# A change to a kernel

A Trainium2 kernel in Tile for eight cores. Each change is traced through the code before it is run; then its result is given, and at the end why.

## The inputs

From the reference program:

~~~python
D_MODEL = 2048
BATCH = 1
SEQ = 256
DEPTH = 2
D_A = D_MODEL // 2
A_HEAD = 128
A_HEADS = D_A // A_HEAD
A_CHUNK = 128
D_B = D_MODEL // 2
B_GROUPS = 4
B_GROUP = D_B // B_GROUPS
B_WINDOWS = (2, 4, 8, 16)
D_C = D_MODEL
C_HEAD = 128
C_HEADS = D_C // C_HEAD
C_CHUNK = 64
D_FF = 5632
CONV_W = 3
N_EVEN = (DEPTH + 1) // 2
N_ODD = DEPTH // 2
ALPHA = (2 * DEPTH) ** 0.25
BETA = (8 * DEPTH) ** -0.25
LN_EPS = 1e-5
kernel_name = 'hybrid_gmlp_pool_hgrn2_convffn_deepnorm'
_first_inputs = setup_float32
_narrow_inputs = setup_float32
~~~

The reference program's inputs, by name, type and shape, before any split over the cores:

~~~text
x: bfloat16 [1, 256, 2048]
ev_w_in: bfloat16 [1, 2048, 3072]
ev_ln_v_g: bfloat16 [1, 1024]
ev_ln_v_b: bfloat16 [1, 1024]
ev_w_s: bfloat16 [1, 8, 128, 128]
ev_b_s: bfloat16 [1, 8, 128]
ev_w_pool: bfloat16 [1, 4, 256, 256]
ev_pool_scale: bfloat16 [1, 1024]
ev_w_out: bfloat16 [1, 2048, 2048]
od_w_in: bfloat16 [1, 2048, 8192]
od_norm_g: bfloat16 [1, 2048]
od_w_out: bfloat16 [1, 2048, 2048]
lb_param: bfloat16 [2, 2048]
ffn_w_up: bfloat16 [2, 2048, 11264]
ffn_conv_w: bfloat16 [2, 3, 11264]
ffn_conv_b: bfloat16 [2, 11264]
ffn_w_down: bfloat16 [2, 5632, 2048]
ln1_g: bfloat16 [2, 2048]
ln1_b: bfloat16 [2, 2048]
ln2_g: bfloat16 [2, 2048]
ln2_b: bfloat16 [2, 2048]
~~~

## The kernel

This version passes the check below. Parts that the changes do not touch are left out, as marked.

~~~python
import numpy as np
import ml_dtypes
import concourse.bass as bass
import concourse.tile as tile
import concourse.bass_isa as bass_isa
from concourse import mybir
from concourse.masks import make_identity
BF = mybir.dt.bfloat16
F32 = mybir.dt.float32
I32 = mybir.dt.int32
ALU = mybir.AluOpType
AF = mybir.ActivationFunctionType
AX = mybir.AxisListType
ET = mybir.EngineType
ALL = ("core_a", "core_b", "hbm")
T = 256
D = 2048
FF = 5632
FC = FF // 8
KT = D // 128
EPS = 1e-5
ALPHA = 4 ** 0.25
MAGIC = float(0x5F3759DF)
RB, RC, RS = 3.334403111768857, 4.997372851347683, 2.662969228817982
def input_shard_spec():
    return {
        "ev_w_out": (None, ALL, None),
        "od_norm_g": (None, ALL),
        "od_w_out": (None, ALL, None),
        "lb_param": (None, ALL),
        "ffn_w_down": (None, ALL, None),
    }
# ... lines 33 to 48 left out
def kernel(tc, ins, outs):
# ... lines 50 to 57 left out
    with es:
# ... lines 59 to 64 left out
        HT = range(2)
        xg = [act.tile([128, 8, 256], BF, name=f"xg{h}") for h in HT]
        recv = [act.tile([128, 8, 256], BF, name=f"recv{h}") for h in HT]
        send = [act.tile([128, 8, KT, 16], BF, name=f"send{h}") for h in HT]
        stg = act.tile([128, 8, 4], F32, name="stg")
        xres = [act.tile([128, KT, 16], F32, name=f"xres{h}") for h in HT]
# ... lines 71 to 77 left out
        queue = []
        last = {}
        def pump(n, after=None):
            for _ in range(n):
                if queue:
                    queue.pop(0)(after)
                    after = None
        def wdma(out_ap, in_ap, depth=2):
            queue.append(lambda after: wdma_now(out_ap, in_ap, depth, after))
        def wdma_now(out_ap, in_ap, depth=2, after=None):
            d = nc.sync.dma_start(out=out_ap, in_=in_ap)
            if after is not None:
                tc.add_manual_dep(d.ins, after.ins.name, sync, reason="an exchange first")
            if depth and len(chain) >= depth:
                tc.add_manual_dep(d.ins, chain[-depth].ins.name, sync, reason="few loads in flight")
            chain.append(d)
            for _ in range(1 if "up" in last else 2):
                if small:
                    small.pop(0)()
            return d
        ev = es.enter_context(ExitStack())
        evp = ev.enter_context(tc.sbuf_pool(name="evp", bufs=1))
        zb = cst.tile([128, 512], BF, name="zb")
        nc.vector.memset(zb[:], 0.0)
        def keep_warm(n):
            p = ps.tile([128, 512], F32, tag="out", bufs=2, name="p_warm")
            for _ in range(n):
                nc.tensor.matmul(p[:], zb[:, 0:128], zb[:], start=True, stop=True)
        keep_warm(8)
        warm = cst.tile([128, 1], F32, name="warm")
# ... lines 108 to 110 left out
        for h in HT:
            t = evp.tile([128, D], BF, name=f"xs{h}")
# ... lines 113 to 116 left out
        w2 = evp.tile([128, KT, 256], BF, name="w2")
        w1 = evp.tile([128, KT, 256], BF, name="w1")
        def ev_in(t, base, kq, n=8):
            return nc.sync.dma_start(
                out=t[:, n * kq:n * kq + n, :],
                in_=ins["ev_w_in"][0][128 * n * kq:128 * n * (kq + 1), bass.ds(base, 256)]
                .rearrange("(k p) c -> p k c", p=128))
        for kh in range(2):
            ev_in(w2, pid * 256 + 1024, kh)
        wsr = evp.tile([128, 2, 128], BF, name="wsr")
        band = evp.tile([128, 3, 128], BF, name="band")
        pscol = evp.tile([128, 2], BF, name="pscol")
        vgb = evp.tile([128, 2, 256], BF, name="vgb")
        rcnt = evp.tile([128, 19], F32, name="rcnt")
# ... lines 131 to 138 left out
        rows1 = evp.tile([128, 128], BF, name="rows1")
# ... lines 140 to 147 left out
        wpool = evp.tile([128, 2, 256], BF, name="wpool")
        nc.sync.dma_start(out=wpool[:], in_=ins["ev_w_pool"][0][bass.ds(p4, 1)]
                          .rearrange("o (k p) d -> p (o k) d", p=128))
        bsr = evp.tile([128, 256], BF, name="bsr")
        rone = evp.tile([128, 128], BF, name="rone")
# ... lines 153 to 156 left out
        rows2 = evp.tile([128, 128], BF, name="rows2")
        nc.vector.memset(rows2[:], 0.0)
        cw, cb = ins["ffn_conv_w"], ins["ffn_conv_b"]
        CWROW, CBROW = {}, {}
# ... lines 161 to 176 left out
        ngb = cst.tile([128, 256], BF, name="ngb")
        small.append(lambda: nc.sync.dma_start(out=ngb[:], in_=ins["od_norm_g"][:, :].broadcast_to([128, 256])))
        brow = cst.tile([128, 256], BF, name="brow")
# ... lines 180 to 182 left out
        ta = wgt.tile([128, KT, 768], BF, name="ta")
        tb = wgt.tile([128, KT, 640], BF, name="tb")
        wdn = wgt.tile([128, 6, D], BF, name="wdn")
# ... lines 186 to 198 left out
        def load_down(l):
            w = ins["ffn_w_down"][l]
            nq = 2 + 2 * l
            for q in range(nq):
                c = slice(D // nq * q, D // nq * (q + 1))
                wdma(wdn[:, 0:2, c], w[0:256, c].rearrange("(k p) c -> p k c", p=128), depth=3 + l)
                wdma(wdn[64:128, 5, c], w[256:320, c], depth=3 + l)
                wdma(wdn[:, 2:5, c], w[320:704, c].rearrange("(k p) c -> p k c", p=128), depth=3 + l)
        ident = cst.tile([128, 128], BF, name="ident")
        make_identity(nc, ident[:])
        upper = cst.tile([128, 128], BF, name="upper")
# ... lines 210 to 212 left out
        bmask = cst.tile([128, 128], BF, name="bmask")
        nc.vector.tensor_copy(out=bmask[:], in_=upper[:])
        nc.vector.memset(bmask[0:64, 64:128], 0.0)
        zeros = cst.tile([128, 64], F32, name="zeros")
        nc.vector.memset(zeros[:], 0.0)
        actT = [act.tile([128, 6, 128], BF, name=f"actT{h}") for h in HT]
        for h in HT:
            nc.gpsimd.memset(actT[h][0:64, 5, :], 0.0)
        hs = act.tile([128, 11, 2 + T], F32, name="hs")
        nc.vector.memset(hs[:, :, 0:2], 0.0)
        wpar = cst.tile([128, 1], F32, name="wpar")
# ... lines 224 to 226 left out
        def newton(x, tag):
            n = x.shape[-1]
            yi = tmp.tile([128, n], I32, name="nw_i" + tag)
# ... lines 230 to 233 left out
            t = tmp.tile([128, n], F32, name="nw_t" + tag)
# ... lines 235 to 238 left out
            q = tmp.tile([128, n], F32, name="nw_q" + tag)
            nc.vector.scalar_tensor_tensor(out=q[:], in0=t[:], scalar=-RB, in1=t[:], op0=ALU.add, op1=ALU.mult)
            yield
            z = tmp.tile([128, n], F32, name="nw_z" + tag)
            nc.vector.scalar_tensor_tensor(out=z[:], in0=q[:], scalar=RC, in1=y, op0=ALU.add, op1=ALU.mult)
            return z
        def drain(g):
            while True:
                try:
                    next(g)
                except StopIteration as e:
                    return e.value
        def steps(gen, n):
            for _ in range(n):
                next(gen, None)
        def drive(main, side, n):
            while True:
                try:
                    next(main)
                except StopIteration as e:
                    return e.value
                for _ in range(n):
                    next(side, None)
        def bc_t(col):
            return col.rearrange("p (c o) -> p c o", o=1).broadcast_to([128, KT, 16])
        def bc_c(row):
            return row.rearrange("p (o t) -> p o t", o=1).broadcast_to([128, KT, 16])
        def reduce_scatter(h):
            sem = next(sem_iter)
            n = cc.remote_dma_broadcast_einops(
                recv[h][:], send[h][:].rearrange("p s c t -> p s (c t)"), remote_sem=sem,
                rearrange="R p S f -> S p R f")
            cc.wait_inc(sem, n, acquire=[recv[h][:]])
        def layer_norm(h, gcol, bcol, pe, rows=False, stat=False, late=False):
            r = recv[h]
            s = tmp.tile([128, KT, 16], F32, name="ln_s", bufs=2)
            sf = s[:].rearrange("p c t -> p (c t)")
            xf = xres[h][:].rearrange("p c t -> p (c t)")
            if pe:
                part = ps.tile([128, 256], F32, tag="m", name="p_ln")
                n = 6 if stat else 8
                for k in range(n):
                    last["sum"] = nc.tensor.matmul(part[:], ident[:], r[:, k, :], start=(k == 0), stop=(k == n - 1))
                if stat:
                    for k in (6, 7):
# ... lines 284 to 286 left out
            else:
                t1 = tmp.tile([128, 4, 256], BF, name="ln_t1", bufs=1)
                nc.vector.tensor_tensor(out=t1[:], in0=r[:, 0:4, :], in1=r[:, 4:8, :], op=ALU.add)
                yield
                t2 = tmp.tile([128, 2, 256], F32, name="ln_t2", bufs=1)
# ... lines 292 to 299 left out
            sq = tmp.tile([128, KT, 16], F32, name="ln_sq", bufs=2)
            m2 = tmp.tile([128, 16], F32, name="ln_m2")
            st = tmp.tile([128, 32], F32, name="ln_st")
            ar = tmp.tile([128, 32], F32, name="ln_ar")
            if pe:
                nc.scalar.activation(sq[:], s[:], AF.Square)
            last["red"] = nc.vector.tensor_reduce(out=st[:, 0:16], in_=s[:].rearrange("p c t -> p t c"), axis=AX.X, op=ALU.add)
            nc.gpsimd.partition_all_reduce(ar[:, 0:16], st[:, 0:16], 128, bass_isa.ReduceOp.add)
            yield
# ... lines 309 to 314 left out
            mt = tmp.tile([128, 16], F32, name="ln_mv")
# ... lines 316 to 319 left out
            d = tmp.tile([128, KT, 16], F32, name="ln_d", bufs=2)
# ... lines 321 to 323 left out
            var = tmp.tile([128, 16], F32, name="ln_var")
# ... lines 325 to 342 left out
            if rows:
                xb = tmp.tile([128, 2, 16, 8], BF, name="ln_xr")
# ... lines 345 to 352 left out
            xb = tmp.tile([128, KT, 16], BF, name="ln_xb")
            last["xb", h] = nc.vector.tensor_tensor(out=xb[:], in0=d[:], in1=bc_t(bcol), op=ALU.add)
            yield
            return xb, d
        def all_gather(h, xb):
            sem = next(sem_iter)
            n = cc.remote_dma_broadcast_einops(
                xg[h][:], xb, remote_sem=sem, repeat="R p f -> S p R f")
            cc.wait_inc(sem, n, acquire=[xg[h][:]])
        def proj_out(h, lhs, rhs, nk, evac="av", late=(), early=3):
            tiles = {}
            units = ((0, 4), (4, 4), (8, 4), (12, 2), (14, 2))
            def mm(q, ks, first, last_):
                c0, n = units[q]
                if first:
                    if late and q == 3 and early > 3:
                        tiles[q] = ps.tile([128, 4, 128], F32, tag="up", name="p_out")
                    elif q == 2:
                        tiles[q] = ps.tile([128, 4, 128], F32, tag="m", name="p_out")
                    else:
                        tiles[q] = ps.tile([128, 4, 128], F32, tag="out", bufs=2, name="p_out")
# ... lines 374 to 383 left out
            for q, (c0, n) in enumerate(units):
# ... lines 385 to 390 left out
                if evac[q % len(evac)] == "a":
                    last["out", h] = nc.scalar.copy(out=dst, in_=src)
                else:
                    last["out", h] = nc.vector.tensor_copy(out=dst, in_=src)
                yield
            reduce_scatter(h)
        def post(which, l, h, alone=False, stat=False, late=False):
            xb, d = yield from layer_norm(h, ln_col(which, 0, l), ln_col(which, 1, l), alone, stat=stat, late=late)
            all_gather(h, xb[:].rearrange("p c t -> p (c t)"))
            yield
            last["ln", h] = nc.vector.tensor_tensor(out=xres[h][:], in0=d[:], in1=bc_t(ln_col(which, 1, l)), op=ALU.add)
        xT = [evp.tile([128, KT, 128], BF, name=f"xT{h}") for h in HT]
        for h in HT:
            for q in range(2):
                p = ps.tile([128, 8, 128], BF, tag="up", name="p_t")
# ... lines 406 to 412 left out
        vst = evp.tile([128, 2, 2], F32, name="vst")
        vg, xbs = [], []
        pv = [ps.tile([128, 256], F32, tag="m", name=f"p_v{h}") for h in HT]
# ... lines 416 to 419 left out
        g16 = evp.tile([128, 256], F32, name="g16")
        for h in HT:
            g = evp.tile([128, 256], F32, name=f"vg{h}")
            nc.scalar.activation(g[:], pv[h][:], AF.Gelu_apprx_tanh, accum_out=vst[:, h, 0:1])
            q = evp.tile([128, 256], F32, name="vsq")
            stat = nc.scalar.activation(q[:], g[:], AF.Square, accum_out=vst[:, h, 1:2])
            vg.append(g)
            t = evp.tile([128, 256], BF, name=f"xbs{h}")
            nc.vector.tensor_copy(out=t[:], in_=pv[h][:])
            xbs.append(t)
            if h == 0:
                nc.vector.tensor_scalar(out=g16[:], in0=vgb[:, 0, :], scalar1=role[:, 0:1], scalar2=32 / RS,
                                        op0=ALU.mult, op1=ALU.mult)
                psc = evp.tile([128, 2], F32, name="psc")
                nc.vector.tensor_scalar(out=psc[:], in0=pscol[:], scalar1=role[:, 1:2], scalar2=None, op0=ALU.mult)
                vb1 = evp.tile([128, 256], BF, name="vb1")
                nc.vector.tensor_scalar(out=vb1[:], in0=vgb[:, 1, :], scalar1=role[:, 0:1], scalar2=None, op0=ALU.mult)
            nc.vector.tensor_tensor(out=g[:], in0=g[:], in1=g16[:], op=ALU.mult)
        wout = evp.tile([128, 2, D], BF, name="wout")
# ... lines 439 to 442 left out
        xown = evp.tile([32, D], BF, name="xown")
# ... lines 444 to 448 left out
        pu = [ps.tile([128, 2, 128], F32, tag="m", name=f"p_u{h}") for h in HT]
        def u_part(kh, h, j):
            for k in range(8 * kh, 8 * kh + 8):
                nc.tensor.matmul(pu[h][:, j, :], w1[:, k, 128 * j:128 * j + 128], xT[h][:, k, :],
                                 start=(k == 0 and j == 0), stop=(k == KT - 1 and j == 1))
        u_part(0, 0, 0)
        u_part(0, 0, 1)
        wsT = evp.tile([128, 2, 128], BF, name="wsT")
        p = ps.tile([128, 2, 128], BF, tag="out", bufs=2, name="p_ws")
# ... lines 458 to 462 left out
        pT = [evp.tile([128, 2, 128], BF, name=f"pT{h}") for h in HT]
        for h in HT:
            p = ps.tile([128, 2, 128], F32, tag="up", name="p_pool")
# ... lines 466 to 480 left out
        ug = [evp.tile([128, 2, 128], F32, name=f"ug{h}") for h in HT]
        def u_gelu(h):
            g = ug[h]
            nc.scalar.activation(g[:], pu[h][:], AF.Gelu_apprx_tanh)
            nc.scalar.activation(g[:, 0, :], g[:, 0, :], AF.Identity, bias=psc[:, 0:1], scale=role[:, 0:1])
        def u_rest(h):
            g = ug[h]
            nc.vector.tensor_scalar(out=g[:, 1, :], in0=g[:, 1, :], scalar1=role[:, 0:1], scalar2=psc[:, 1:2],
                                    op0=ALU.mult, op1=ALU.add)
# ... lines 490 to 492 left out
        u_part(1, 0, 1)
        u_gelu(0)
        pg = [ps.tile([128, 2, 128], F32, tag="up", name=f"p_gate{h}") for h in HT]
        def pool_part(h):
            for i in range(2):
                for j in range(2):
                    nc.tensor.matmul(pg[h][:, i, :], wpool[:, j, 128 * i:128 * i + 128], pT[h][:, j, :],
                                     start=(i == 0 and j == 0), stop=False)
                nc.tensor.matmul(pg[h][:, i, :], rone[:], bsr[:, 128 * i:128 * i + 128], start=False, stop=False)
        pool_part(0)
        vs = evp.tile([128, 2, 2], F32, name="vs")
        nc.vector.tensor_reduce(out=vs[:].rearrange("p h s -> p (h s)"),
                                in_=stg[:, 0:4, :].rearrange("p r f -> p f r"), axis=AX.X, op=ALU.add)
        vvar = evp.tile([128, 2], F32, name="vvar")
        nc.vector.scalar_tensor_tensor(out=vvar[:], in0=vs[:, :, 0], scalar=1.0 / 1024, in1=vs[:, :, 0],
                                       op0=ALU.mult, op1=ALU.mult)
        nvm = evp.tile([128, 2], F32, name="nvm")
        nc.vector.tensor_scalar(out=nvm[:], in0=vs[:, :, 0], scalar1=-1.0 / 1024, scalar2=None, op0=ALU.mult)
        nc.vector.scalar_tensor_tensor(out=vvar[:], in0=vs[:, :, 1], scalar=1024 * EPS, in1=vvar[:],
                                       op0=ALU.add, op1=ALU.subtract)
        ng = newton(vvar[:], "v")
        def v_center(h):
            nc.vector.scalar_tensor_tensor(out=vg[h][:], in0=g16[:], scalar=nvm[:, h:h + 1], in1=vg[h][:],
                                           op0=ALU.mult, op1=ALU.add)
        next(ng)
        next(ng)
        v_center(0)
        vr = drain(ng)
        ys = []
        ys = [evp.tile([128, 2, 128], BF, name=f"y0{h}") for h in HT]
        def v_norm(h):
            vb = evp.tile([128, 256], BF, name=f"vnb{h}")
            nc.vector.scalar_tensor_tensor(out=vb[:], in0=vg[h][:], scalar=vr[:, h:h + 1], in1=vb1[:],
                                           op0=ALU.mult, op1=ALU.add)
            return vb
        def gate(h, vb):
            for j in range(2):
                nc.tensor.matmul(pg[h][:, j, :], vb[:, 128 * j:128 * j + 128], wsT[:, j, :], start=False, stop=(j == 1))
        def mix(h):
            nc.vector.tensor_tensor(out=ys[h][:], in0=pg[h][:], in1=ug[h][:], op=ALU.mult)
        def mix_out(h):
            return proj_out(h, lambda k, c: wout[:, k, 128 * c:128 * c + 128], lambda k: ys[h][:, k, :], 2,
                            "avava" if h else "vaaav")
        u_part(1, 1, 0)
        gate(0, v_norm(0))
        u_rest(0)
        mix(0)
        v_center(1)
        vnb1 = v_norm(1)
        u_part(1, 1, 1)
        u_gelu(1)
        mo = mix_out(0)
        steps(mo, 2)
        pool_part(1)
        gate(1, vnb1)
        u_rest(1)
        mix(1)
        drain(mo)
        p = ps.tile([128, KT, 32], BF, tag="m", name="p_own")
        for ct in range(KT):
            nc.tensor.transpose(p[:, ct, :], xown[:, 128 * ct:128 * ct + 128], ident[0:32, 0:32])
        for h in HT:
            nc.scalar.copy(out=xres[h][:], in_=p[:, :, 16 * h:16 * h + 16])
        drain(mix_out(1))
        lcols = cst.tile([128, 128], F32, name="lcols")
        p = ps.tile([128, 128], BF, tag="up", name="p_col")
        nc.tensor.transpose(p[:], rows1[:], ident[:])
        for b in range(2):
            nc.scalar.activation(lcols[:].rearrange("p (w b c) -> p w b c", w=2, b=2)[:, :, b, :],
                                 p[:].rearrange("p (w b c) -> p w b c", w=2, b=2)[:, :, b, :],
                                 AF.Copy, scale=1.0 if b else D ** 0.5 / RS)
        load_up(0)
        load_down(0)
        pump(3)
        last["up"] = True
        pump(1, last["out", 0])
        def conv_col(l, j, i, t):
            if i == 2:
                at = 80 + l * 3 + j if j < 3 else 86 + l
            else:
                at, nt = (CWROW if j < 3 else CBROW)[0 if t < 2 else 2]
                at += ((l * 3 + j if j < 3 else l) * 2 + i) * nt + (t if t < 2 else t - 2)
            return c2[:, at:at + 1]
        def ln_col(which, b, l):
            at = ((which - 1) * 2 + b) * 32 + l * 16
            return lcols[:, at:at + 16]
        c2 = cst.tile([128, 128], F32, name="c2")
        def param_cols():
            p = ps.tile([128, 128], BF, tag="up", name="p_col")
            nc.tensor.transpose(p[:], rows2[:], ident[:])
            nc.scalar.copy(out=c2[:], in_=p[:])
        def merge(a, b, na, nb):
            live = [a, b]
            while live:
                for g, n in ((a, na), (b, nb)):
                    for _ in range(n):
                        if g in live:
                            try:
                                next(g)
                            except StopIteration:
                                live.remove(g)
        pa, pb = post(1, 0, 0, True, True), post(1, 0, 1, True)
        steps(pa, 1)
        pump(4, last["sum"])
        while small:
            small.pop(0)()
        steps(pa, 10)
        nc.scalar.activation(warm[:], warm[:], AF.Silu)
        steps(pb, 1)
        steps(pa, 2)
        steps(pb, 1)
        pump(2, last["red"])
        drain(pb)
        drain(pa)
        pump(1, last["ln", 0])
        pump(100)
        keep_warm(10)
        param_cols()
        ev.close()
        odt = es.enter_context(tc.sbuf_pool(name="odt", bufs=1, reuse_waits="tile"))
        odp = es.enter_context(tc.sbuf_pool(name="odp", bufs=1, reuse_waits="tile"))
        def xrhs(h, k):
            return xg[h][:, :, 16 * k:16 * k + 16]
        def up_lhs(i, t):
            if i == 2:
                return lambda k: ta[:, k, 256:384]
            if (i == 0) == (t < 2):
                o = 128 * t if i == 0 else 384 + 128 * (t - 2)
                return lambda k: ta[:, k, o:o + 128]
            o = 128 * t if i == 1 else 256 + 128 * (t - 2)
            return lambda k: tb[:, k, o:o + 128]
        def up_conv(l, h, t, p, kinds, tail=None):
            o = 2 + 128 * h
            s0 = 2 * t if t < 5 else 10
            lo, n = min(i % 2 for i in kinds), len(kinds)
            nc.scalar.copy(out=hs[:, s0 + lo:s0 + lo + n, o:o + 128], in_=p[:, lo:lo + n, :])
            av = {}
            for i in kinds:
                av[i % 2] = tmp.tile([128, 128], F32, name=f"cv{i}", bufs=4)
                nc.scalar.activation(av[i % 2][:], p[:, i % 2, :], AF.Identity, bias=conv_col(l, 3, i, t),
                                     scale=conv_col(l, 2, i, t))
            for k, sh in ((1, 1), (0, 2)):
                for i in kinds:
                    a = av[i % 2]
                    nc.vector.scalar_tensor_tensor(out=a[:], in0=hs[:, s0 + i % 2, o - sh:o - sh + 128],
                                                   scalar=conv_col(l, k, i, t), in1=a[:], op0=ALU.mult, op1=ALU.add)
                if k and tail:
                    tail()
                if k and last.get("hook"):
                    last.pop("hook")()
            return av
        def ffn_up(l, h, pairs, split_at=()):
            tail = None
            for t in pairs:
                kinds = (0, 1) if t < 2 else (1, 0) if t < 5 else (2,)
                split = t in split_at or (t == pairs[-1] and t < 5)
                av = {}
                for part in ([(i,) for i in kinds] if split else [kinds]):
                    p = ps.tile([128, 2, 128], F32, tag="up", name="p_up")
                    for i in part:
                        w = up_lhs(i, t)
                        for k in range(KT):
                            nc.tensor.matmul(p[:, i % 2, :], w(k), xrhs(h, k), start=(k == 0), stop=(k == KT - 1))
                    yield
                    av.update(up_conv(l, h, t, p, part, tail))
                    tail = None
                    if part[-1] == kinds[-1]:
                        def tail(t=t, av=av, parts=(0, 1), keep={}):
                            if 0 in parts:
                                keep[t] = tmp.tile([128, 128], F32, name="sa")
                            sa = keep[t]
                            if t < 5:
                                if 0 in parts:
                                    nc.scalar.activation(sa[:], av[0][:], AF.Silu)
                                if 1 not in parts:
                                    return
                                nc.vector.tensor_tensor(out=actT[h][:, t, :], in0=sa[:], in1=av[1][:], op=ALU.mult)
                            else:
                                nc.scalar.activation(sa[64:128, :], av[0][0:64, :], AF.Silu)
                                nc.vector.tensor_tensor(out=actT[h][64:128, 5, :], in0=sa[64:128, :],
                                                        in1=av[0][64:128, :], op=ALU.mult)
                    yield
            if t < 5:
                tail(parts=(0,))
                yield
                tail(parts=(1,))
            else:
                tail()
        def ffn_down(l, h):
            return proj_out(h, lambda k, c: wdn[:, k, 128 * c:128 * c + 128], lambda k: actT[h][:, k, :], 6,
                            "avava" if (l, h) == (0, 0) else "aaava" if l and h else "a", late=(3, 4) if l or h else (4,), early=4 if l or h else 2)
        def adv(main, n, side=None, m=0):
            for _ in range(n):
                next(main, None)
                if side is not None:
                    steps(side, m)
        def ffn(l):
            drain(ffn_up(l, 1, (0, 1)))
            drain(ffn_up(l, 0, (5,)))
            drain(ffn_up(l, 1, (5,)))
            drain(ffn_up(l, 0, (2, 3, 4)))
            up = ffn_up(l, 1, (2, 3), (2,))
            adv(up, 2)
            drain(ffn_down(l, 0))
            pump(9, last["out", 0])
            side_a = post(2, l, 0, True, late=2)
            def ln_step():
                steps(side_a, 1)
            adv(up, 5)
            ln_step()
            adv(up, 2)
            ln_step()
            drain(up)
            ln_step()
            up = ffn_up(l, 1, (4,))
            adv(up, 1)
            ln_step()
            last["hook"] = ln_step
            adv(up, 1)
            steps(side_a, 2)
            adv(up, 1)
            ln_step()
            last["hook"] = ln_step
            adv(up, 1)
            ln_step()
            adv(up, 1)
            ln_step()
            drain(up)
            drive(ffn_down(l, 1), side_a, 3)
            drain(side_a)
            pump(3, last["ln", 0])
            pump(2, last["out", 1])
        wod = [odp.tile([128, KT, 256], BF, name=f"wod{i}") for i in range(2)]
        wig = odp.tile([128, KT, 2, 256], BF, name="wig")
        for i in (1, 0, 2, 3):
            for kh in range(4):
                dst = (wod[i][:, 4 * kh:4 * kh + 4, :] if i < 2 else wig[:, 4 * kh:4 * kh + 4, i - 2, :])
                wdma(dst, ins["od_w_in"][0][512 * kh:512 * kh + 512, bass.ds(pid * 256 + 2048 * i, 256)]
                     .rearrange("(k p) c -> p k c", p=128), depth=3)
        wodo = odp.tile([128, 2, D], BF, name="wodo")
        for k in range(2):
            for q in range(2):
                wdma(wodo[:, k, 1024 * q:1024 * q + 1024],
                     ins["od_w_out"][0][128 * k:128 * k + 128, 1024 * q:1024 * q + 1024], depth=3)
        pump(len(queue) - 14)
        drain(ffn_up(0, 0, (0, 1)))
        lbt = cst.tile([128, 2], F32, name="lbt")
        nc.vector.tensor_tensor(out=lbt[:], in0=c2[:, 88:90], in1=c2[:, 90:92], op=ALU.subtract)
        nc.scalar.activation(lbt[:], lbt[:], AF.Tanh, scale=0.5)
        lc1 = cst.tile([128, 2], F32, name="lc1")
        nc.vector.tensor_scalar(out=lc1[:], in0=lbt[:], scalar1=0.25, scalar2=0.25, op0=ALU.mult, op1=ALU.add)
        lc0 = cst.tile([128, 2], F32, name="lc0")
        nc.vector.tensor_scalar(out=lc0[:], in0=lc1[:], scalar1=-1.0, scalar2=1.0, op0=ALU.mult, op1=ALU.add)
        lcm = cst.tile([128, 2], F32, name="lcm")
        nc.vector.tensor_scalar(out=lcm[:], in0=lc1[:], scalar1=-1.0, scalar2=None, op0=ALU.mult)
        ngr = cst.tile([128, 256], F32, name="ngr")
        nc.vector.tensor_scalar(out=ngr[:], in0=ngb[:], scalar1=0.5 / RS, scalar2=None, op0=ALU.mult)
        ngh = cst.tile([128, 2], F32, name="ngh")
        nc.vector.tensor_scalar(out=ngh[:], in0=c2[:, 92:94], scalar1=0.5 / RS, scalar2=None, op0=ALU.mult)
        half = cst.tile([128, 2], F32, name="half")
        nc.vector.memset(half[:], 0.0)
        nc.vector.memset(half[0:64, 0:1], 1.0)
        nc.vector.memset(half[64:128, 1:2], 1.0)
        ffn(0)
        nc.sync.dma_start(out=brow[:], in_=brow_in)
        load_up(1)
        load_down(1)
        pump(16)
        Sw = [None]
        decay_to_end = [odp.tile([128, 2, 2, 64], F32, name=f"decay{h}") for h in HT]
        for h in HT:
            nc.gpsimd.memset(decay_to_end[h][:, :, :, 63:64], 1.0)
        qpad = [odp.tile([128, 2, 192], BF, name=f"qpad{h}") for h in HT]
        for h in HT:
            nc.gpsimd.memset(qpad[h][:, :, 64:128], 0.0)
        Sb = [[None, None], [None, None]]
        od = [{}, {}]
        def od_proj(h):
            pfq = [ps.tile([128, 2, 128], F32, tag="m", name=f"p_{n}") for n in "fq"]
            od[h]["p"] = pfq
            xc = odp.tile([128, KT, 128], BF, name="xc")
            nc.vector.tensor_copy(out=xc[:].rearrange("p c (r t) -> p c r t", r=8),
                                  in_=xg[h][:].rearrange("p r (c t) -> p c r t", t=16))
            for i in range(2):
                for hd in range(2):
                    for k in range(KT):
                        nc.tensor.matmul(pfq[i][:, hd, :], wod[1 - i][:, k, 128 * hd:128 * hd + 128],
                                         xrhs(h, k), start=(k == 0), stop=(k == KT - 1))
                    yield
            pi = ps.tile([128, 256], F32, tag="m", name="p_i")
            pg = ps.tile([128, 2, 128], F32, tag="m", name="p_g")
            od[h]["pig"] = pi, pg
            for k in range(KT):
                nc.tensor.matmul(pi[:], xc[:, k, :], wig[:, k, 0, :], start=(k == 0), stop=(k == KT - 1))
                if k % 8 == 7:
                    yield
            if h:
                for k in range(KT):
                    nc.tensor.matmul(pg[:].rearrange("p d e -> p (d e)"), xc[:, k, :], wig[:, k, 1, :],
                                     start=(k == 0), stop=(k == KT - 1))
                    if k % 4 == 3:
                        yield
                return
            for hd in range(2):
                for k in range(KT):
                    nc.tensor.matmul(pg[:, hd, :], wig[:, k, 1, 128 * hd:128 * hd + 128], xrhs(h, k),
                                     start=(k == 0), stop=(k == KT - 1))
                    if k % 4 == 3:
                        yield
        def od_elem(h):
            pf, pq = od[h]["p"]
            th = odt.tile([128, 2, 128], F32, name="od_th")
            qs = odt.tile([128, 2, 128], F32, name="od_qs")
            f = odt.tile([128, 2, 128], F32, name="od_f")
            kk = odt.tile([128, 2, 128], F32, name="od_k")
            F = odt.tile([128, 2, 2, 64], F32, name=f"od_F{h}")
            kd = odt.tile([128, 2, 128], BF, name=f"od_kd{h}")
            G = decay_to_end[h]
            f4 = f[:].rearrange("p d (n c) -> p d n c", c=64)
            rl = odt.tile([128, 2, 2], F32, name="od_rl")
            od[h].update(F=F, kd=kd)
            nc.scalar.activation(th[:], pf[:], AF.Tanh, scale=0.5)
            for hd in range(2):
                nc.scalar.activation(f[:, hd, :], th[:, hd, :], AF.Identity, bias=lc0[:, hd:hd + 1],
                                     scale=lc1[:, hd:hd + 1])
            yield
            for hd in range(2):
                for n in range(2):
                    nc.vector.tensor_tensor_scan(out=F[:, hd, n, :], data0=f4[:, hd, n, :],
                                                 data1=zeros[:], initial=1.0, op0=ALU.mult, op1=ALU.add)
                    if hd == 0 and n == 0:
                        for j in range(2):
                            nc.scalar.activation(kk[:, j, :], th[:, j, :], AF.Identity, bias=lc1[:, j:j + 1],
                                                 scale=lcm[:, j:j + 1])
                    yield
                    nc.vector.tensor_tensor_scan(out=G[:, hd, n, 62::-1], data0=f4[:, hd, n, 63:0:-1],
                                                 data1=zeros[:, 0:63], initial=1.0, op0=ALU.mult, op1=ALU.add)
                    yield
            nc.scalar.activation(qs[:], pq[:], AF.Silu)
            nc.vector.reciprocal(rl[:], F[:, :, :, 63])
            yield
            nc.vector.tensor_tensor(out=kd[:], in0=kk[:], in1=G[:].rearrange("p d n c -> p d (n c)"), op=ALU.mult)
            yield
            for hd in range(2):
                for n in range(2):
                    nc.vector.scalar_tensor_tensor(out=qpad[h][:, hd, 128 * n:128 * n + 64],
                                                   in0=qs[:, hd, 64 * n:64 * n + 64], scalar=rl[:, hd, n:n + 1],
                                                   in1=F[:, hd, n, :], op0=ALU.mult, op1=ALU.mult)
                    yield
        def od_val(h):
            vb = odt.tile([128, 2, 128], BF, name=f"od_vb{h}")
            nc.scalar.copy(out=vb[:].rearrange("p d e -> p (d e)"), in_=od[h]["pig"][0][:])
            od[h]["vb"] = vb
        def od_gate(h):
            gg = odt.tile([128, 2, 128], F32, name=f"od_gg{h}")
            od[h]["gg"] = gg
            gt = odt.tile([128, 2, 128], F32, name="od_gt")
            nc.scalar.activation(gt[:], od[h]["pig"][1][:], AF.Tanh, scale=0.5)
            od[h]["gt"] = gt
        def od_gain(h, hd=0):
            gg, gt = od[h]["gg"], od[h]["gt"]
            if h:
                nc.vector.scalar_tensor_tensor(out=gg[:].rearrange("p d e -> p (d e)"),
                                               in0=gt[:].rearrange("p d e -> p (d e)"), scalar=1.0, in1=ngr[:],
                                               op0=ALU.add, op1=ALU.mult)
                return
            if hd:
                nc.vector.tensor_scalar(out=gg[:, 1, :], in0=gt[:, 1, :], scalar1=1.0, scalar2=ngh[:, 1:2],
                                        op0=ALU.add, op1=ALU.mult)
            else:
                nc.scalar.activation(gg[:, 0, :], gt[:, 0, :], AF.Identity, bias=ngh[:, 0:1], scale=ngh[:, 0:1])
        def od_attn(h):
            kd, F = od[h]["kd"], od[h]["F"]
            three = {"tag": "m"} if h else {"tag": "up"}
            pt = ps.tile([128, 2, 128], BF, tag="up", name="p_kT")
            for hd in range(2):
                nc.tensor.transpose(pt[:, hd, :], kd[:, hd, :], ident[:])
            p = ps.tile([128, 2, 128], F32, tag="up", name="p_att")
            for hd in range(2):
                rhs = qpad[h][:, hd, :].rearrange("p (n c) -> p n c", c=64)[:, 0:3:2, :]
                nc.tensor.matmul(p[:, hd, :], kd[:, hd, :], rhs, start=True, stop=True)
            kT = odt.tile([128, 2, 128], BF, name="od_kT")
            nc.scalar.copy(out=kT[:], in_=pt[:])
            vb = od[h]["vb"]
            vc = odt.tile([128, 2, 2, 128], BF, name="od_vc")
            def scores():
                nc.vector.tensor_tensor(out=at[:], in0=p[:],
                                        in1=bmask[:].rearrange("p (o t) -> p o t", o=1).broadcast_to([128, 2, 128]),
                                        op=ALU.mult)
            at = odt.tile([128, 2, 128], BF, name="od_at")
            if h == 0:
                scores()
            for n in range(1 if h else 2):
                nc.vector.tensor_scalar(out=vc[:, n], in0=vb[:], scalar1=half[:, n:n + 1], scalar2=None, op0=ALU.mult)
            if h == 1:
                sb = odt.tile([128, 2, 128], BF, name="od_sb10")
                Sb[1][0] = sb
                s1 = odt.tile([128, 2, 128], F32, name="od_s1")
                for hd in range(2):
                    nc.vector.tensor_scalar(out=s1[:, hd, :], in0=Sw[0][:, hd, :], scalar1=F[:, hd, 0, 63:64],
                                            scalar2=F[:, hd, 1, 63:64], op0=ALU.mult, op1=ALU.mult)
                scores()
                for hd in range(2):
                    nc.scalar.activation(sb[:, hd, :], Sw[0][:, hd, :], AF.Copy, scale=F[:, hd, 0, 63:64])
            yield
            pu = ps.tile([128, 2, 2, 128], F32, name="p_upd", **three)
            for hd in range(2):
                for n in range(1 if h else 2):
                    nc.tensor.matmul(pu[:, hd, n, :], kT[:, hd, :], vc[:, n, hd, :], start=True, stop=True)
            sw = odt.tile([128, 2, 128], F32, name=f"od_sw{h}")
            sb = odt.tile([128, 2, 128], BF, name=f"od_sb{h}1")
            Sb[h][1] = sb
            for hd in range(2):
                if h == 0:
                    nc.scalar.activation(sb[:, hd, :], pu[:, hd, 0, :], AF.Copy, scale=F[:, hd, 1, 63:64])
                else:
                    nc.vector.scalar_tensor_tensor(out=sb[:, hd, :], in0=pu[:, hd, 0, :], scalar=F[:, hd, 1, 63:64],
                                                   in1=s1[:, hd, :], op0=ALU.mult, op1=ALU.add)
            yield
            p = ps.tile([128, 2, 128], F32, name="p_o", **three)
            for hd in range(2):
                terms = [(at[:, hd, :], vb[:, hd, :])]
                for n in range(2):
                    if Sb[h][n] is not None:
                        terms.append((qpad[h][:, hd, 64 * n:64 * n + 128], Sb[h][n][:, hd, :]))
                for i, (a, b) in enumerate(terms):
                    nc.tensor.matmul(p[:, hd, :], a, b, start=(i == 0), stop=(i == len(terms) - 1))
            ss = odt.tile([128, 2], F32, name="od_ss")
            junk = odt.tile([128, 2, 128], F32, name="od_junk")
# ... lines 922 to 924 left out
            if h == 0:
                src = odt.tile([128, 2, 128], F32, name="od_o")
                nc.scalar.copy(out=src[:], in_=p[:])
            yield
            def next_state():
                Sw[0] = sw
                for hd in range(2):
                    u0 = odt.tile([128, 128], F32, name="od_u0")
                    nc.scalar.copy(out=u0[:], in_=pu[:, hd, 1, :])
                    nc.vector.scalar_tensor_tensor(out=sw[:, hd, :], in0=pu[:, hd, 0, :], scalar=F[:, hd, 1, 63:64],
                                                   in1=u0[:], op0=ALU.mult, op1=ALU.add)
# ... lines 936 to 943 left out
            y = odt.tile([128, 2, 128], BF, name="od_y")
# ... lines 945 to 956 left out
        def od_turn(h):
            y = od[h]["y"]
            pt = ps.tile([128, 2, 128], BF, tag="up", name="p_yT")
            for hd in range(2):
                nc.tensor.transpose(pt[:, hd, :], y[:, hd, :], ident[:])
            yT = odt.tile([128, 2, 128], BF, name="od_yT")
            if h:
                nc.scalar.copy(out=yT[:], in_=pt[:])
            else:
                nc.vector.tensor_tensor(out=yT[:], in0=pt[:], in1=od[h]["gg"][:], op=ALU.mult)
            od[h]["yT"] = yT
        def od_out(h):
            yT = od[h]["yT"]
            return proj_out(h, lambda k, c: wodo[:, k, 128 * c:128 * c + 128], lambda k: yT[:, k, :], 2, "avava")
# ... lines 971 to 998 left out
        drain(ln)
        pump(1, last["ln", 1])
        keep_warm(2)
        drain(od_out(0))
        pump(10, last["out", 0])
        od[0]["next"]()
        pr, ln, el, at = od_proj(1), post(1, 1, 0, True), od_elem(1), od_attn(1)
# ... lines 1006 to 1021 left out
        steps(ln, 3)
        pump(len(queue) - 7, last["xb", 0])
        drain(el)
        steps(at, 1)
# ... lines 1026 to 1029 left out
        def post_final(h, pe, stat=False):
            xb, _ = yield from layer_norm(h, ln_col(2, 0, 1), ln_col(2, 1, 1), pe, True, stat)
            p = ps.tile([128, 2, 128], BF, tag="up", name="p_fin")
            for q in range(2):
                nc.tensor.transpose(p[:, q, :], xb[:, q].rearrange("p t c -> p (t c)"), ident[:])
            rows = odt.tile([128, 256], BF, name=f"rows{h}")
            nc.vector.tensor_tensor(out=rows[:], in0=p[:].rearrange("p q d -> p (q d)"), in1=brow[:], op=ALU.add)
            yield
            all_gather(h, rows[:])
        def store(h, after=None):
            d = nc.sync.dma_start(
                out=out[128 * h:128 * h + 128, :].rearrange("(R t) (c j) -> (t c) R j", t=16, j=256),
                in_=xg[h][:])
            if after is not None:
                tc.add_manual_dep(d.ins, after.ins.name, sync, reason="the last exchange first")
        up = ffn_up(1, 0, (0, 1, 5, 2, 3, 4), (0, 1))
        adv(up, 1)
        steps(at, 1)
        drain(at)
        adv(up, 1)
        adv(up, 1)
        adv(up, 2)
        od_turn(1)
        adv(up, 2)
        drain(od_out(1))
        pump(100, last["out", 1])
        adv(up, 3)
        adv(up, 1)
        side = post(1, 1, 1, True)
        steps(side, 1)
        adv(up, 1)
        steps(side, 2)
        adv(up, 1)
        steps(side, 3)
        last["hook"] = lambda: steps(side, 1)
        adv(up, 1)
        adv(up, 2)
        steps(side, 1)
        adv(up, 1)
        last["hook"] = lambda: steps(side, 1)
        adv(up, 2)
        steps(side, 1)
        drain(up)
        drain(side)
        drain(ffn_down(1, 0))
        side = post_final(0, True)
        up = ffn_up(1, 1, (0, 5, 1, 2, 3, 4))
        adv(up, 4)
        steps(side, 1)
        drain(up)
        down = ffn_down(1, 1)
        adv(down, 4)
        steps(side, 10)
        drain(down)
# ... lines 1084 to 1086 left out
        steps(side, 1)
        store(0, last["sum"])
        drain(side)
        store(1)
~~~

## The check

Each version is built for the chip and then run in the instruction-level simulator with its race detector on. The run must end, and the outputs must be finite and agree with the reference within bounds. A version can fail by a data race, a semaphore race, a deadlock, NaN or inf, wrong values, a read of memory that it has not written, or a refusal by the build. The simulator fills memory that was never written with NaN and refuses most reads of bytes that still belong to an earlier tile. Tile gives a tile its slot at its first write; tiles of one tag take their slots in the order in which the code first writes them, while other ready work may be reordered; a deadlock over slots is found when the kernel is built. The race detector takes semaphore waits and drains, with what follows from them, as order. Queue order serves between TensorE's matmuls and transposes, except in the row-tile case below; on another engine it does not order a compute instruction's write after an earlier compute instruction's read, whatever the distance. It also counts as data races, when nothing orders them, two engines on one PSUM bank and 32-partition quadrant, reads included; two matmuls from different row tiles of one tiling mode into one bank and quadrant; and two Pool instructions in which different Q7 cores both read or both write the same 16 partitions, the cores being counted from each operand's start partition. A wait on an engine's compute instruction covers its earlier compute instructions. Most reads of SBUF or PSUM bytes last written under another tensor's name are refused, padding included.

## Change 1, to the kernel above

~~~diff
--- before.py
+++ after.py
@@ -690,34 +690,29 @@
             drain(ffn_up(l, 1, (0, 1)))
             drain(ffn_up(l, 0, (5,)))
             drain(ffn_up(l, 1, (5,)))
+            up = ffn_up(l, 1, (2, 3), (2,))
+            adv(up, 2)
             drain(ffn_up(l, 0, (2, 3, 4)))
-            up = ffn_up(l, 1, (2, 3), (2,))
             adv(up, 2)
             drain(ffn_down(l, 0))
             pump(9, last["out", 0])
             side_a = post(2, l, 0, True, late=2)
             def ln_step():
                 steps(side_a, 1)
-            adv(up, 5)
+            adv(up, 3)
+            up4 = ffn_up(l, 1, (4,))
+            adv(up4, 1)
+            drain(up)
+            adv(up4, 1)
+            steps(side_a, 2)
+            adv(up4, 1)
+            steps(side_a, 2)
+            last["hook"] = ln_step
+            adv(up4, 1)
+            steps(side_a, 2)
+            adv(up4, 1)
             ln_step()
-            adv(up, 2)
-            ln_step()
-            drain(up)
-            ln_step()
-            up = ffn_up(l, 1, (4,))
-            adv(up, 1)
-            ln_step()
-            last["hook"] = ln_step
-            adv(up, 1)
-            steps(side_a, 2)
-            adv(up, 1)
-            ln_step()
-            last["hook"] = ln_step
-            adv(up, 1)
-            ln_step()
-            adv(up, 1)
-            ln_step()
-            drain(up)
+            drain(up4)
             drive(ffn_down(l, 1), side_a, 3)
             drain(side_a)
             pump(3, last["ln", 0])
~~~

### Trace

1. The diff, hunk by hunk (one hunk, all inside `ffn(l)`).
 - `up = ffn_up(l, 1, (2, 3), (2,))` with `adv(up, 2)` moves above `drain(ffn_up(l, 0, (2, 3, 4)))`. It touches PSUM tag "up", the "cv1" tiles, `hs` slot rows and `xg[1]`.
 - After that drain the old creation line goes, and the old `adv(up, 2)` now makes trips 3 and 4.
 - `adv(up, 5)` becomes `adv(up, 3)`. `up4 = ffn_up(l, 1, (4,))` starts before `drain(up)`, so two "up" tiles can be open at once.
 - The `side_a` steps are regrouped as 2, 2, one hook, 2, 1 in place of the old spread with two hooks.
 - `drain(up)` at the end becomes `drain(up4)`. `ffn_down(l, 1)` and the pumps stay.

2. Trips of `up` by hand. For t=2, `kinds` is `(1, 0)` and `split` is true through `split_at`, giving parts (1,) and (0,). t=3 is `pairs[-1]`, so it is split too. The trips are: 1 matmuls t2 i=1; 2 conv of it; 3 matmuls t2 i=0; 4 conv; 5 to 8 the same for t=3; 9 `tail(parts=(0,))`; then the second tail part and the end.
 New code: trips 1 and 2 before the h=0 drain, 3 and 4 after it, 5 to 7 after `ffn_down(l, 0)`, 8 onward in `drain(up)`. Every trip is still made exactly once, so the count closes.

3. Do the moved matmuls have their inputs? Trip 1 runs `nc.tensor.matmul(p[:, i % 2, :], w(k), xrhs(h, k), ...)` with h=1. `xrhs(1, k)` reads `xg[1]`, already read by `drain(ffn_up(l, 1, (0, 1)))` above. For t=2, i=1, `(i == 0) == (t < 2)` is False == False, hence true, and o = 384 in `ta`; the h=0 call for t=2 uses the same columns. The load itself is in `load_up`, left out, but Tile tracks the write to `ta`. This closes: the matmul only runs earlier, with the same operands.

4. Does the moved conv have its inputs? Trip 2 calls `up_conv(0, 1, 2, p, (1,), None)`.
 - `o = 2 + 128 * h` = 130; `s0 = 2 * t` = 4; `lo` = 1, `n` = 1.
 - `nc.scalar.copy(out=hs[:, s0 + lo:s0 + lo + n, o:o + 128], ...)` writes row 5, columns 130 to 257.
 - The activation writes the "cv1" tile from PSUM.
 - For k=1, sh=1, `in0=hs[:, s0 + i % 2, o - sh:o - sh + 128]` is row 5, columns 129 to 256.
 - For k=0, sh=2, it is row 5, columns 128 to 255.
 Columns 128 and 129 therefore lie outside the piece this call wrote.

5. Who writes row 5, columns 128 and 129? The printed writers of `hs` are `nc.vector.memset(hs[:, :, 0:2], 0.0)`, covering columns 0 and 1 only, and the copy in `up_conv`. With h=0, o = 2 and the copy covers columns 2 to 129. Row 5 belongs to t=2, i=1 (2·2+1). The h=0 call with t=2 is the only one that fills row 5, columns 128 and 129, and it sits inside `drain(ffn_up(l, 0, (2, 3, 4)))`.
 Calls made earlier: `drain(ffn_up(0, 0, (0, 1)))` fills rows 0 to 3 for h=0; `ffn_up(l, 1, (0, 1))` fills rows 0 to 3 for h=1; the two (5,) calls fill row 10. None touches row 5.
 The unchanged order kept each h=0 call ahead of the matching h=1 call, because the causal convolution takes its two-column halo from the first half. The diff puts the h=1 conv of t=2, i=1 ahead of that writer.

6. Can anything reorder the read behind the write? Tile derives dependencies from traced order. The traced read in trip 2 precedes the traced h=0 copy, so the edge runs from read to later write and keeps the copy after the read. Waiting the other way would need a dependence that does not exist. The fault is thus present on every schedule.

7. What do the two columns hold? `hs` is one `act.tile([128, 11, 2 + T], F32, name="hs")`, and this is layer 0: the only `ffn` call is `ffn(0)`, before any `up_conv` with l=1. No earlier layer has left values in row 5. The few unseen lines near the declaration (224 to 226) follow `wpar`, and no printed line clears row 5 beyond columns 0 and 1. The bytes are unwritten, and the simulator holds NaN there. The first `scalar_tensor_tensor` (sh=1) reads one such column per partition, and the second reads two. Through `a` this would reach `actT[1][:, 2, 0:2]`, but the read of unwritten memory comes first.

8. Is the second early part affected? Trips 3 and 4 come after the h=0 drain, so row 4, columns 128 and 129 have been written for t=2, i=0. The t=3 rows 6 and 7 and t=4 rows 8 and 9 are also filled by that drain before `up` trip 6 and `up4`. Only trip 2 is out of order.

9. Could the longer life of the "cv1" tile deadlock? Its slot count is `bufs=4`. First writes in order: `up` t2, then h=0 t2, t3, t4, then `up` t3 as the fifth. If the fifth took the first's slot, it would wait for the multiply in `tail` for t2. That tail needs `av[0]` from trip 4 and `sa`, neither depending on the fifth tile by data. The h=0 "cv1" tiles also release in their own drain, so no cycle is visible.

10. PSUM tag "up" around `up4`: trip 7 leaves one `p_up` awaiting its conv, `adv(up4, 1)` opens a second, and `drain(up)` reads the first. `ffn_down(0, 0)` has `early` = 2, so its q=3 tile takes "out", not "up". The older `pg` pair already holds two "up" tiles at once. This closes without a cycle.

11. The hook: `last["hook"] = ln_step` is set after `up4` trips 1 to 3 (matmul, conv, matmul), so trip 4's conv pops it at k=1. No stale hook remains. `drive(ffn_down(l, 1), side_a, 3)` and `drain(side_a)` finish the remaining `side_a` steps. The body of `layer_norm` is partly left out, but fewer steps before `drive` only shift work later.

12. Weighing: the slot, PSUM and hook questions close. The certain fault is trip 2 of `up`, reading `hs[:, 5, 128:130]` before the h=0 call that writes it, in layer 0 where nothing has ever filled those bytes. NaN spreading onward would be the consequence, and ranks after the read itself. The forecast is failure by a read of never-written memory.

Verdict before the run: it reads memory that it has not written, or goes out of bounds (chance of passing: 3 in 100).

### Result

The version read memory that it had not written, or went out of bounds.

~~~text
concourse.bass_interp.WorkerFailure: Worker process crashed during simulation: 1 (exit code 1), 2 (exit code 1), 3 (exit code 1), 4 (exit code 1), 5 (exit code 1), 6 (exit code 1), 7 (exit code 1), 8 (exit code 1)
Worker 1 raised RuntimeError: Attempt to read data for sbuf tensor hs_199 (id: 42) accessed memory that's partially uninitialized
(The other workers' errors are in this exception's `raised`, and on stderr.)
~~~

## Trying a fix

Step 5 found it: the tensor `hs_199` of the message is the tile `hs`, and its "partially uninitialized" bytes are column 129 of row 5, which the sh=1 read takes first. The repair must trace the h=0 conv of t=2 before trip 2 of `up`; the early start can otherwise stay.

~~~diff
--- before.py
+++ after.py
@@ -691,7 +691,9 @@
             drain(ffn_up(l, 0, (5,)))
             drain(ffn_up(l, 1, (5,)))
+            up0 = ffn_up(l, 0, (2, 3, 4))
+            adv(up0, 2)
             up = ffn_up(l, 1, (2, 3), (2,))
             adv(up, 2)
-            drain(ffn_up(l, 0, (2, 3, 4)))
+            drain(up0)
             adv(up, 2)
             drain(ffn_down(l, 0))
~~~

For h=0, t=2 is unsplit, so two trips make its matmuls and its conv, and the copy fills rows 4 and 5 through column 129. Trip 2 of `up` then reads written bytes. No `p_up` tile stays open across the switch. The fifth "cv1" tile meets four slots, whose first holder is freed by an h=0 tail. The remaining risk is the regrouped `side_a` steps, whose body is partly left out; it seems small. Chance of passing: 88 in 100.

The patched version passed the check.

The pass confirms that the h=0, t=2 copy had to come before trip 2 of `up`; it proves nothing for a chip, where the patched version was not run. The patch cures the fault. It gives up part of the early start: the h=1 work of t=2, i=1 now follows the matmuls and convolution of h=0, t=2, but still precedes those of t=3 and t=4. The other printed `ffn_up` calls show no further place to mend.

## Why change 1 failed

The rule comes from the code and the check: the second half's convolution needs the first half's last two columns, so the h=0 copy of a row must be traced before the h=1 read of it. The old order drained h=0 first. The result on a chip would be harmed too (not run): stale bytes would enter the first two columns of `actT[1][:, 2, :]`, and the traced order holds the write behind the read.

The trace in hindsight. The forecast was right, decided by steps 4 and 5. One side statement is false. Step 10 says "The older `pg` pair already holds two "up" tiles at once"; `mix(0)` reads `pg[0]` before `pool_part(1)` first writes `pg[1]`, so the pair need not be held together. `p_kT` and `p_att` in `od_attn` do overlap in the traced order, so step 10's conclusion can stand. Step 11 leaned on `layer_norm`, partly left out. The crash came "during simulation", so the build found no slot deadlock, which settles steps 9 and 10 for the build of the failing version. The patched version keeps the `up4` lines and the regrouped `side_a` steps and passed, which bears out step 11.

To carry over. When a half's convolution is moved ahead of the other half's work, check for each row which call writes the halo columns it reads (here `o - 2` and `o - 1`) and that this call is traced first.
